# A change to a kernel

A Trainium2 kernel in Tile. Each change is traced through the code before it is run; then its result is given, and at the end why.

## The inputs

From the reference program:

~~~python
D_MODEL = 1024
BATCH = 1
SEQ = 2048
DEPTH = 1
D_MIX = 2 * D_MODEL
HEAD_DIM = 64
A_WIDTH = D_MIX // 4
A_HEADS = A_WIDTH // HEAD_DIM
B_WIDTH = D_MIX // 4
B_HEADS = B_WIDTH // HEAD_DIM
C_WIDTH = D_MIX // 2
C_HEADS = C_WIDTH // HEAD_DIM
CONV_A_WIDTH = 31
GMLP_CHUNK = 128
SSM_STATE = 128
SSM_GROUPS = 2
SSM_CONV = 4
SSD_CHUNK = 128
D_CONV_C = C_WIDTH + 2 * SSM_GROUPS * SSM_STATE
D_IN_PROJ = 2 * A_WIDTH + 2 * B_WIDTH + C_WIDTH + D_CONV_C + C_HEADS
D_FF = 4 * D_MODEL
EPS = 1e-5
kernel_name = "hybrid_conv_gmlp_ssd_trunk"
_first_inputs = setup_inputs
_narrow_inputs = setup_inputs
~~~

The reference program's inputs, by name, type and shape:

~~~text
x: float32 [1, 2048, 1024]
norm1_g: float32 [1, 1024]
w_in: float32 [1, 1024, 4624]
conv_a_w: float32 [1, 31, 512]
conv_a_b: float32 [1, 512]
ln_a_g: float32 [1, 512]
ln_a_b: float32 [1, 512]
ln_b_g: float32 [1, 512]
ln_b_b: float32 [1, 512]
w_spatial: float32 [1, 8, 128, 128]
b_spatial: float32 [1, 8, 128]
conv_c_w: float32 [1, 4, 1536]
conv_c_b: float32 [1, 1536]
dt_bias: float32 [1, 16]
a_log: float32 [1, 16]
d_skip: float32 [1, 16]
norm_c_g: float32 [1, 1024]
w_out: float32 [1, 2048, 1024]
norm2_g: float32 [1, 1024]
w_ff1: float32 [1, 1024, 4096]
w_ff2: float32 [1, 4096, 1024]
final_g: float32 [1024]
~~~

## The kernel

This version passes the check below. Parts that the changes do not touch are left out, as marked.

~~~python
from contextlib import ExitStack
import concourse.bass as bass
import concourse.tile as tile
from concourse import mybir
from concourse.masks import make_identity
from concourse._compat import with_exitstack
F32 = mybir.dt.float32
F32R = mybir.dt.float32r
AF = mybir.ActivationFunctionType
ALU = mybir.AluOpType
PSUM = bass.MemoryType.PSUM
DRAM = bass.MemoryType.DRAM
P = 128
S = 2048
D = 1024
T = 1024
NHALF = S // T
NB = T // 512
KT = D // P
NCH = T // P
EPS = 1e-5
A_OFF, U_OFF, V_OFF, Z_OFF, X_OFF, DT_OFF = 0, 1024, 1536, 2048, 3072, 4608
TAPS_A = 31
TAPS_C = 4
FB = 2
ORDER = ("a0 x8 x10 d0 x0 x1 a1 x2 x3 z0 z1 z2 z3 s0 a2 x9 x11 x4 x5 z4 a3 x6 x7 b0 b1 z5 b2 b3 z6 z7 s1",) * NHALF
RAWB = 4
EVAC, PRI_S, PRI_L, PRI_X = 600, 60, 150, 300
LAG_S, LAG_A1, LAG_A2, LAG_B1, LAG_B2, LAG_N, LAG_DT, LAG_H = 3000, 12000, 5000, 1000, 5000, 5000, 20000, 4000
LAG_I, LAG_E, LAG_X = 16000, 6000, -6000
# ... lines 31 to 37 left out
):
    nc = tc.nc
    x2 = x[0]
    out2 = out[0]
    win, wout, wff1, wff2 = w_in[0], w_out[0], w_ff1[0], w_ff2[0]
    def pool(stack, name, bufs=1, **kw):
        return stack.enter_context(tc.tile_pool(name=name, bufs=bufs, **kw))
    dram = pool(ctx, "dram", space=DRAM)
    y_d = [dram.tile([2 * D, T], F32, name=f"y_d{h}") for h in range(NHALF)]
    xbc_d = [dram.tile([1536, T], F32, name=f"xbc_d{h}") for h in range(NHALF)]
    zs_d = [dram.tile([D, T], F32, name=f"zs_d{h}") for h in range(NHALF)]
    acs_d = [dram.tile([P, P], F32, name=f"acs_d{h}") for h in range(NHALF)]
    x1_d = [dram.tile([T, D], F32, name=f"x1_d{h}") for h in range(NHALF)]
    h2_d = [dram.tile([D, T], F32, name=f"h2_d{h}") for h in range(NHALF)]
    const = pool(ctx, "const")
    opnd = pool(ctx, "opnd", bufs=KT * NB)
    mixers = ctx.enter_context(ExitStack())
    constm = pool(mixers, "constm")
    ssd = pool(mixers, "ssd", bufs=2, reuse_waits="tile")
    ph2 = ctx.enter_context(ExitStack())
    wp = pool(ph2, "wp", bufs=2, side="right", reuse_waits="tile")
    ph1 = ctx.enter_context(ExitStack())
    cv = pool(ph1, "cv", bufs=2, side="right", reuse_waits="tile")
    psb_stack = ctx.enter_context(ExitStack())
    psb = pool(psb_stack, "psb", bufs=2, space=PSUM)
    psa_stack = ctx.enter_context(ExitStack())
    psa = pool(psa_stack, "psa", bufs=2, space=PSUM, side="right")
    def hi_lo(name):
        return (opnd.tile([P, 512], F32R, tag="hi", name=f"hi_{name}"),
                opnd.tile([P, 512], F32R, tag="lo", name=f"lo_{name}"))
    ident = const.tile([P, P], F32, name="ident")
    make_identity(nc, ident)
    mhalf = const.tile([P, 16], F32, name="mhalf")
    nc.vector.memset(mhalf, -0.5)
    vecs = const.tile([P, 56], F32, name="vecs")
    N1, N2, NG, CAB, LAG, LAB, LBG, LBB, CCB = 0, 8, 16, 24, 28, 32, 36, 40, 44
    tri = constm.tile([P, P], F32, name="tri")
# ... lines 75 to 77 left out
    ones = constm.tile([P, P], F32, name="ones")
    nc.vector.memset(ones, 1.0)
    cen = constm.tile([P, P], F32, name="cen")
# ... lines 81 to 84 left out
    avg512 = constm.tile([P, 2], F32, name="avg512")
    nc.vector.memset(avg512, 1.0 / 512)
    caw = constm.tile([P, TAPS_A * 4], F32, name="caw")
    ccw = constm.tile([P, TAPS_C * 12], F32, name="ccw")
    dsk = constm.tile([P, 8], F32, name="dsk")
    dtb = constm.tile([P, 16], F32, name="dtb")
    sel = constm.tile([P, 16], F32, name="sel")
# ... lines 92 to 94 left out
    negA = constm.tile([P, 16], F32, name="negA")
    bsp = constm.tile([P, 4, P], F32, name="bsp")
    wsT = constm.tile([P, 8, P], F32, name="wsT")
    def setup_load(rows):
        st = cv.tile([P, P], F32, tag="sm", name="st", bufs=3)
        for r0, ap, m in rows:
            nc.scalar.dma_start(st[r0:r0 + m, :], ap)
        return st
    def setup_tr(st, n, dst):
        tp = psb.tile([P, 512], F32, tag="tr", name="tp")
        nc.tensor.transpose(out=tp[:, :n], in_=st[:n, :], identity=ident[:n, :n])
        nc.vector.tensor_copy(dst, tp[:, :n])
    def setup_first():
        setup_tr(setup_load([(0, norm1_g[0].rearrange("(r p) -> r p", p=P), 8)]), 8, vecs[:, 0:8])
    def setup_rest():
# ... lines 110 to 118 left out
        dbc = cv.tile([P, 16], F32, tag="v8", name="dbc")
# ... lines 120 to 126 left out
        wsp = cv.tile([P, 8, P], F32, tag="aa", name="wsp", bufs=1)
# ... lines 128 to 136 left out
    def setup_spatial(wsp):
        yield clk.pe + 1500
        for q in range(2):
            tp = psb.tile([P, 512], F32, tag="tr", name="tpw")
# ... lines 141 to 144 left out
        for q in range(2):
            tp = psb.tile([P, 512], F32, tag="tr", name="tpr")
# ... lines 147 to 155 left out
    clk = Clk()
    gens = []
    def V(n, after=0.0):
        clk.dve = max(clk.dve, clk.pe, after) + n / 0.96 + 70
        return clk.dve
    def A(n, after=0.0):
        clk.act = max(clk.act, clk.pe, after) + n / 1.2 + 150
        return clk.act
    def G(n, after=0.0):
        clk.pool = max(clk.pool, clk.pe, after) + n * 2.4 + 200
        return clk.pool
    def pump():
        for _ in range(8):
            moved = False
            for g in list(gens):
                if g[0] <= clk.pe:
                    moved = True
                    try:
                        g[0] = next(g[1])
                    except StopIteration:
                        gens.remove(g)
            if not moved:
                break
    def finish(keys):
        while any(g[2] in keys for g in gens):
            clk.pe = max(clk.pe, min(g[0] for g in gens if g[2] in keys))
            pump()
    def spawn(gen, key):
        gens.append([clk.pe, gen, key])
    def evac():
        return tc.high_priority(offset=EVAC)
    def split_w(pl, src, nk, ncol, tag, name, rk, bufs=2, rbufs=2, rpl=None):
        hi = pl.tile([P, nk, ncol], F32R, tag=tag + "hi", name=f"whi_{name}", bufs=bufs)
        lo = pl.tile([P, nk, ncol], F32R, tag=tag + "lo", name=f"wlo_{name}", bufs=bufs)
        sv = src.rearrange("(k p) c -> p k c", p=P)
        with evac():
            for k0 in range(0, nk, rk):
                raw = (rpl or pl).tile([P, rk, ncol], F32, tag=tag + "raw", name=f"wraw_{name}_{k0}", bufs=rbufs)
                nc.sync.dma_start(raw, sv[:, k0:k0 + rk, :])
                nc.scalar.copy(hi[:, k0:k0 + rk, :], raw)
                nc.vector.tensor_sub(lo[:, k0:k0 + rk, :], raw, hi[:, k0:k0 + rk, :].bitcast(F32))
                A(rk * ncol)
                V(rk * ncol)
        return hi, lo
    def mm3(pairs, n):
        for i, outs in enumerate(pairs):
            for j, (ps, (lh, ll), (rh, rl)) in enumerate(outs):
                nc.tensor.matmul(ps, lh, rh, start=(i == 0 and j == 0), stop=False)
                nc.tensor.matmul(ps, lh, rl, start=False, stop=False)
                nc.tensor.matmul(ps, ll, rh, start=False, stop=(i == n - 1 and j == len(outs) - 1))
                clk.pe += 3 * (109.0 if rh.shape[-1] <= 256 else 216.0)
            if i % 4 == 3:
                pump()
    def load_split(src, name, g=None):
        hi, lo = hi_lo(name)
        raw = const.tile([P, 512], F32, tag="raw", name=f"raw_{name}", bufs=RAWB)
        with evac():
            nc.sync.dma_start(raw, src)
            if g is None:
                nc.scalar.copy(hi, raw)
                nc.vector.tensor_sub(lo, raw, hi.bitcast(F32))
            else:
                nc.scalar.activation(hi, raw, AF.Copy, scale=g)
                nc.vector.scalar_tensor_tensor(lo, raw, g, hi.bitcast(F32), op0=ALU.mult, op1=ALU.subtract)
        A(512)
        V(512)
        return hi, lo
    def rstd_of(ss, n, scale, eps_first=True):
        nc.gpsimd.tensor_scalar(ss, ss, scale, EPS, op0=ALU.mult, op1=ALU.add)
        nc.gpsimd.tensor_tensor(ss, ss, mhalf[:, 0:n], op=ALU.pow)
        clk.pool += n * 170
        return G(n)
    prev = {}
    dts = {}
    ystat = constm.tile([P, NHALF * NCH * 2], F32, name="ystat")
    def ssd_load(h, c, g):
# ... lines 232 to 234 left out
        xch = ssd.tile([P, 6, P], F32, tag="xch", name=f"xch_{u}")
# ... lines 236 to 238 left out
        zs = ssd.tile([P, 4, P], F32, tag="zs", name=f"zs_{u}")
        nc.sync.dma_start(zs, zs_d[h].rearrange("(j p) t -> p j t", p=P)[:, 4 * g:4 * g + 4, tok])
        abc = ssd.tile([P, 8, P], F32, tag="abc", name=f"abc_{u}")
# ... lines 242 to 244 left out
    def ssd_s1(w, old):
# ... lines 246 to 249 left out
        tr = psb.tile([P, 512], F32, tag="tr", name=f"tr_{u}")
        nc.tensor.matmul(tr[:, 0:P], bT, cT, start=True, stop=True)
        nc.tensor.transpose(out=tr[:, P:2 * P], in_=bT, identity=ident)
        tx = psb.tile([P, 512], F32, tag="tr", name=f"tx_{u}")
# ... lines 254 to 258 left out
        cbm = ssd.tile([P, P], F32, tag="cbm", name=f"cbm_{u}")
        nc.vector.tensor_mul(cbm, tr[:, 0:P], tri)
        V(P)
        btok = ssd.tile([P, P], F32, tag="btok", name=f"btok_{u}")
        nc.scalar.copy(btok, tr[:, P:2 * P])
        A(P)
        xdt = ssd.tile([P, 512], F32, tag="xdt", name=f"xdt_{u}")
# ... lines 266 to 269 left out
        dec = ssd.tile([P, 16], F32, tag="dec", name=f"dec_{u}")
# ... lines 271 to 275 left out
        xdec = ssd.tile([P, 512], F32, tag="xdec", name=f"xdec_{u}", bufs=1)
# ... lines 277 to 279 left out
        e_t = ssd.tile([P, 8, P], F32, tag="e", name=f"e_{u}")
# ... lines 281 to 284 left out
        nc.scalar.activation(e_t, e_t, AF.Exp, scale=-1.0)
# ... lines 286 to 288 left out
        if not w["first"]:
            cx = ssd.tile([P, 4, P], F32, tag="cx", name=f"cx_{u}")
# ... lines 291 to 297 left out
    def ssd_s2(w):
        u, g, first, xdt, e_t, cx, xch = w["u"], w["g"], w["first"], w["xdt"], w["e"], w["cx"], w["xch"]
        if not first:
            op = psb.tile([P, 512], F32, tag="st", name=f"op_{u}", bufs=1)
# ... lines 302 to 308 left out
        yp = psb.tile([P, 512], F32, tag="y", name=f"yp_{u}", bufs=1)
# ... lines 310 to 315 left out
        y2 = ssd.tile([P, 4, P], F32, tag="y2", name=f"y2_{u}")
# ... lines 317 to 327 left out
        sq = ssd.tile([P, 4, P], F32, tag="sq", name=f"sq_{u}", bufs=1)
# ... lines 329 to 334 left out
    def ssd_state(w):
        u, g, first = w["u"], w["g"], w["first"]
        if not w["last"]:
            sp = psb.tile([P, 512], F32, tag="st", name=f"sp_{u}", bufs=1)
            nc.tensor.matmul(sp, w["btok"], w["xdec"], start=True, stop=True)
            clk.pe += 858
            if first:
                prev[g] = ssd.tile([P, 512], F32, tag=f"prev{g}", name=f"prev{g}", bufs=1)
# ... lines 343 to 350 left out
    def ssd_s3(w, tr):
        vp = tr[:, 2 * P:2 * P + 2]
        nc.tensor.matmul(vp, w["sq"][:, 0, :], avg512, start=True, stop=True)
        clk.pe += 212
        col = (w["h"] * 2 + w["g"]) * NCH + w["c"]
        nc.scalar.copy(ystat[:, col:col + 1], vp[:, 0:1])
        A(1)
    def ssd_half(h, g):
        units = [(c, g) for c in range(NCH)]
        n = len(units)
        ws = [ssd_load(h, *units[0])]
        yield clk.pe + (LAG_I if g else 6000)
        for i in range(n + 2):
# ... lines 364 to 370 left out
            with tc.high_priority(offset=PRI_S):
                if i < n:
                    ssd_s1(ws[i], old)
                elif old is not None:
                    ssd_s3(old, psb.tile([P, 512], F32, tag="tr", name=f"vp_{old['u']}"))
# ... lines 376 to 378 left out
    halo_a = constm.tile([P, 4, TAPS_A - 1], F32, name="halo_a")
    halo_c = constm.tile([P, 12, TAPS_C - 1], F32, name="halo_c")
    nc.vector.memset(halo_a, 0.0)
    nc.vector.memset(halo_c, 0.0)
    def norm1_load(h, nb, where):
        xs = []
        ss = constm.tile([P, 4], F32, tag="ss", name=f"ss_{h}_{nb}", bufs=2)
        for i, (pl, tag, n, bufs) in enumerate(where):
            r0 = h * T + nb * 512 + i * P
            parts = []
            junk = cv.tile([P, D], mybir.dt.bfloat16, tag="junk", name=f"junk_{h}_{nb}_{i}", bufs=1)
            for c0 in range(0, D, n):
                xt = pl.tile([P, n], F32, tag=tag, name=f"xt_{h}_{nb}_{i}_{c0}", bufs=bufs)
# ... lines 392 to 394 left out
                else:
                    s2 = constm.tile([P, 1], F32, tag="ssb", name=f"ssb_{h}_{nb}_{i}")
# ... lines 397 to 406 left out
    def norm1_tr(hT, xs, nb):
        hT[nb] = []
        for k in range(KT):
# ... lines 410 to 412 left out
            tp = pl.tile([P, 512], F32, tag=tag, name="tpx")
# ... lines 414 to 423 left out
    def proj(hT, w, n):
        if n == 1:
            finish([("h", 1)])
            mid()
        ps = psa.tile([P, 512], F32, tag="mm", name="mm")
        def pairs():
            for k in range(KT):
                while len(hT[n]) < min(KT, k + 3):
                    next(lead)
                yield [(ps, (w[0][:, k, :], w[1][:, k, :]), hT[n][k])]
        mm3(pairs(), KT)
        return ps
    def centred(src, name):
        with tc.high_priority(offset=PRI_L):
            return centred_(src, name)
    def centred_(src, name):
        pc = psa.tile([P, 512], F32, tag="ln", name=f"pc_{name}")
# ... lines 441 to 443 left out
        sq = cv.tile([P, 512], F32, tag="sq", name=f"sq_{name}")
        nc.scalar.activation(sq, pc, AF.Square)
        t = A(512)
        v8 = cv.tile([P, 8], F32, tag="v8", name=f"v8_{name}")
# ... lines 448 to 455 left out
    def gen_a(h, t, ht):
        while a_done[0] < 4 * h + t:
            yield clk.pe + 1000
        acc = cv.tile([P, T], F32, tag="aa", name=f"ca_{h}_{t}", bufs=1)
# ... lines 460 to 469 left out
        for n in range(NB):
# ... lines 471 to 474 left out
            tp = psa.tile([P, 512], F32, tag="ln", name=f"ta_{h}_{t}_{n}")
# ... lines 476 to 478 left out
            yt = cv.tile([P, 512], F32, tag="yt", name=f"ya_{h}_{t}_{n}")
# ... lines 480 to 483 left out
    def seg_a(h, hT, t):
# ... lines 485 to 487 left out
        ht = cv.tile([P, TAPS_A - 1 + T], F32, tag="ha", name=f"ht_{h}_{t}", bufs=2)
# ... lines 489 to 491 left out
        def gate(n):
            pg = proj(hT, wg, n)
            sgs[n] = cv.tile([P, 512], F32, tag="ev", name=f"sg_{h}_{t}_{n}", bufs=3)
            with evac():
                nc.scalar.activation(sgs[n], pg, AF.Sigmoid)
            A(512)
        def value(n):
            pv = proj(hT, wv, n)
            o = TAPS_A - 1 + n * 512
            with evac():
                nc.vector.tensor_mul(ht[:, o:o + 512], pv, sgs[n])
            V(512)
# ... lines 504 to 519 left out
    def gen_b(h, t, n, gv, ug):
# ... lines 521 to 523 left out
        pm = psa.tile([P, 512], F32, tag="ln", name="pm")
# ... lines 525 to 530 left out
        yt = cv.tile([P, 512], F32, tag="yt", name=f"yb_{h}_{t}_{n}")
# ... lines 532 to 538 left out
    def seg_b(h, hT, t):
# ... lines 540 to 542 left out
        for n in range(NB):
            pv = proj(hT, w, n)
            gv = cv.tile([P, 512], F32, tag="gv", name=f"gv_{h}_{t}_{n}", bufs=2)
# ... lines 546 to 550 left out
        for n in range(NB):
            pu = proj(hT, w, n)
            ug = cv.tile([P, 512], F32, tag="ev", name=f"ug_{h}_{t}_{n}", bufs=3)
# ... lines 554 to 556 left out
            spawn(gen_b(h, t, n, gvs[n], ug), ("b", h))
    def gen_x(h, j, cin, acc):
        for k in range(TAPS_C - 1):
            with tc.high_priority(offset=PRI_X):
                nc.vector.scalar_tensor_tensor(acc, cin[:, k:k + T], ccw[:, k * 12 + j:k * 12 + j + 1], acc,
                                               op0=ALU.mult, op1=ALU.add)
            V(T)
            yield clk.dve + LAG_X
        nc.scalar.activation(acc, acc, AF.Silu)
        A(T)
        nc.gpsimd.dma_start(xbc_d[h][j * P:(j + 1) * P, :], acc)
    def seg_x(h, hT, j):
        w = getw()
        for n in range(NB):
            ps = proj(hT, w, n)
            if n == 0:
                cin = cv.tile([P, TAPS_C - 1 + T], F32, tag="big", name=f"cin_{h}_{j}", bufs=4)
                acc = cv.tile([P, T], F32, tag="big", name=f"cc_{h}_{j}", bufs=4)
# ... lines 575 to 585 left out
    def gen_dt(h, drs):
        yield clk.act + 1500
        td = psa.tile([P, 512], F32, tag="ln", name="td")
# ... lines 589 to 592 left out
        sp = constm.tile([P, P], F32, tag="sp", name=f"sp{h}", bufs=2)
        nc.vector.tensor_add(sp.rearrange("p (c h) -> p c h", h=16), td[:, 0:P].rearrange("p (c h) -> p c h", h=16),
                             dtb.unsqueeze(1).to_broadcast([P, 8, 16]))
        e = cv.tile([P, P], F32, tag="sm", name="e", bufs=3)
        nc.scalar.activation(e, sp, AF.Abs)
        nc.scalar.activation(e, e, AF.Exp, scale=-1.0)
        l = cv.tile([P, P], F32, tag="sm", name="l", bufs=3)
        q = cv.tile([P, P], F32, tag="sm", name="q", bufs=3)
# ... lines 601 to 603 left out
        dz = cv.tile([P, P], F32, tag="sm2", name="dz", bufs=1)
# ... lines 605 to 611 left out
        da = cv.tile([P, P], F32, tag="sm", name="da", bufs=3)
# ... lines 613 to 616 left out
        pa = psa.tile([P, 512], F32, tag="ln", name="pa")
        nc.tensor.matmul(pa[:, 0:P], tri, da, start=True, stop=True)
        acs = constm.tile([P, P], F32, tag="acs", name=f"acs{h}", bufs=2)
# ... lines 620 to 622 left out
        pt = psa.tile([P, 512], F32, tag="ln", name="pt")
        nc.tensor.transpose(out=pt[:, 0:P], in_=acs, identity=ident)
        aT = cv.tile([P, P], F32, tag="sm", name="aT", bufs=3)
# ... lines 626 to 628 left out
    def seg_dt(h, hT):
        w = getw()
        drs = []
        for n in range(NB):
            if n == 1:
                finish([("h", 1)])
            ps = psa.tile([P, 512], F32, tag="mm", name="mm")
# ... lines 636 to 642 left out
            dr = cv.tile([P, 512], F32, tag="ev", name=f"dr_{h}_{n}", bufs=3)
# ... lines 644 to 648 left out
    def seg_z(h, hT, j):
        w = getw()
        for n in range(NB):
            ps = proj(hT, w, n)
            if (h, j) == (NHALF - 1, 7):
                zt = ssd.tile([P, 512], F32, tag="e", name=f"zt_{h}_{j}_{n}")
            else:
                zt = cv.tile([P, 512], F32, tag="ev", name=f"zt_{h}_{j}_{n}", bufs=3)
            with evac():
                nc.scalar.activation(zt, ps, AF.Silu)
            A(512)
            nc.gpsimd.dma_start(zs_d[h][j * P:(j + 1) * P, n * 512:n * 512 + 512], zt)
    ctx.enter_context(tc.manual_schedule(engines={mybir.EngineType.PE}))
    def wtile(h, off, t, nm):
        return split_w(wp, win[:, off + t * P:off + (t + 1) * P], KT, P, "w", f"{nm}{h}{t}", 4, 2, 3)
    steps = []
# ... lines 665 to 674 left out
    def prefetch():
        if wq:
            h, off, t, nm = wq.pop(0)
            if nm == "d":
                wd = wp.tile([P, KT, 32], F32, tag="whi", name=f"wdt{h}", bufs=2)
                nc.vector.memset(wd, 0.0)
                nc.sync.dma_start(wd[:, :, 0:16], win[:, off:off + 16].rearrange("(k p) c -> p k c", p=P))
                wpre.append(wd)
            else:
                wpre.append(wtile(h, off, t, nm))
    def getw():
        prefetch()
        return wpre.pop(0)
    mids = []
    def mid():
        while mids:
            mids.pop(0)()
    hTs = [[None, None] for _ in range(NHALF)]
    BIG = [(cv, "big", D, 4)] * 4
# ... lines 694 to 699 left out
    def next_half(h):
        spawn(norm1_tr(hTs[h], xs1, 0), ("h", 0))
    def first_y():
        finish([("a", 0), ("b", 0), ("s", 0)])
        ynext.append([load_y(0, 0, 0), None])
    ynext = []
    def load_y(h, kb, n):
        return [load_split(y_d[h][(kb * 8 + k) * P:(kb * 8 + k + 1) * P, n * 512:n * 512 + 512],
                           f"y{h}{kb}{k}{n}", None if kb == 0 else vecs[:, NG + k:NG + k + 1]) for k in range(8)]
# ... lines 709 to 735 left out
    ph1.close()
    wo = pool(ph2, "wo", bufs=2, side="right", reuse_waits="tile")
    ac = pool(ph2, "ac", bufs=2 * NCH, side="right", reuse_waits="tile")
    r2 = const.tile([P, NHALF * NCH], F32, name="r2")
    ssp = const.tile([P, NHALF * NCH, 4], F32, name="ssp")
    def gen_n2(h, c0, nq, acc):
        nc.sync.dma_start(x1_d[h][c0 * P:(c0 + 2) * P, nq * NQ:(nq + 1) * NQ].rearrange("(c p) d -> p c d", p=P), acc)
        yield clk.dve + LAG_N
        tp = psa.tile([P, 512], F32, tag="ln", name="tn2")
        for kk in range(2):
            for j in range(2):
                nc.tensor.transpose(out=tp[:, (kk * 2 + j) * P:(kk * 2 + j + 1) * P],
                                    in_=acc[:, j, kk * P:(kk + 1) * P], identity=ident)
        clk.pe += 430
        hs = wo.tile([P, 2, 2 * P], F32, tag="hs", name="hs", bufs=2)
        nc.scalar.copy(hs, tp.rearrange("p (k t) -> p k t", k=2))
        A(512)
        nc.gpsimd.dma_start(h2_d[h].rearrange("(k p) t -> p k t", p=P)[:, 2 * nq:2 * nq + 2, c0 * P:(c0 + 2) * P],
                            hs)
        col = h * NCH + c0
        for j in range(2):
            junk = wo.tile([P, NQ], mybir.dt.bfloat16, tag="junk", name="junk2", bufs=2)
            nc.scalar.activation(junk, acc[:, j, :], AF.Square, accum_out=ssp[:, col + j, nq:nq + 1])
            A(NQ)
        if nq == 3:
            rr = r2[:, col:col + 2]
            nc.vector.reduce_sum(rr, ssp[:, col:col + 2, :], axis=mybir.AxisListType.X)
            nc.vector.tensor_scalar(rr, rr, 1.0 / D, EPS, op0=ALU.mult, op1=ALU.add)
            nc.vector.reciprocal(rr, rr)
    NQ = 256
    NF = 4 * D // P
    ffa_stack = ctx.enter_context(ExitStack())
    def load_wo(h, kb, nq):
        return [split_w((wp, wo)[q], wout[kb * D + q * 512:kb * D + (q + 1) * 512, nq * NQ:(nq + 1) * NQ], 4, NQ, "w",
                        f"o{h}{kb}{nq}{q}", 2, 2, 3, wp) for q in range(2)]
    def load_h2(h, n):
        return [load_split(h2_d[h][k * P:(k + 1) * P, n * 512:n * 512 + 512], f"h2_{h}_{k}_{n}",
                           vecs[:, N2 + k:N2 + k + 1]) for k in range(KT)]
# ... lines 774 to 778 left out
    h2T = [[None, None] for _ in range(NHALF)]
    accs = {}
    def load_x(h, nq):
        for c in range(0, NCH, 2):
            a = ac.tile([P, 2, NQ], F32, tag="acc", name=f"x1_{h}_{c}_{nq}")
            nc.sync.dma_start(a, x2[h * T + c * P:h * T + (c + 2) * P, nq * NQ:(nq + 1) * NQ].rearrange(
                "(c p) d -> p c d", p=P))
            accs[h, c, nq] = a
    load_x(0, 0)
    for bi, (h, kb) in enumerate(blocks):
        if kb == 1:
            yr = const.tile([P, 2 * NCH], F32, tag="yr", name=f"yr{h}", bufs=2)
            nc.vector.tensor_copy(yr, ystat[:, h * 2 * NCH:(h + 1) * 2 * NCH])
            rstd_of(yr, 2 * NCH, 1.0)
        if bi == len(blocks) - 1:
            mixers.close()
            psb_stack.close()
            ffa = pool(ffa_stack, "ffa", bufs=2, reuse_waits="tile")
            ps3 = pool(ffa_stack, "ps3", bufs=4, space=PSUM, reuse_waits="tile")
        ynew = [None, None]
        def preload(n):
            if bi + 1 < len(blocks):
                h_, kb_ = blocks[bi + 1]
                if n == 0:
                    finish([("a", h_), ("b", h_)] if kb_ == 0 else [("s", h_)])
                ynew[n] = load_y(h_, kb_, n)
            else:
                h2T[0][n] = load_h2(0, n)
        for nq in range(4):
# ... lines 808 to 814 left out
            def operands(k, c):
                y = ys[c // 4][k]
                ts = slice(c % 4 * P, c % 4 * P + P)
                return (y[0][:, ts], y[1][:, ts]), (w[k // 4][0][:, k % 4, :], w[k // 4][1][:, k % 4, :])
            for c0 in range(0, NCH, 2):
# ... lines 820 to 822 left out
                ps = psa.tile([P, 512], F32, tag="mm", name="mmo")
# ... lines 824 to 829 left out
                else:
                    ps1 = psa.tile([P, 512], F32, tag="mm", name="mmo1")
# ... lines 832 to 845 left out
    w1q = [(h, f) for h in range(NHALF) for f in range(NF)]
    def load_w1(h, f):
        return split_w(ffa, wff1[:, f * P:(f + 1) * P], KT, P, "w1", f"f1_{h}_{f}", 4, 2, 3)
    w1n = load_w1(*w1q.pop(0))
    def ff1(h, f):
        nonlocal w1n
        w = w1n
        if w1q:
            w1n = load_w1(*w1q.pop(0))
        fhi = ffa.tile([P, T], F32R, tag="fhi", name=f"fhi_{h}_{f}", bufs=4)
        flo = ffa.tile([P, T], F32R, tag="flo", name=f"flo_{h}_{f}", bufs=4)
        for n in range(NB):
            sl = slice(n * 512, n * 512 + 512)
            ps = ps3.tile([P, 512], F32, tag="mm", name="f1")
            mm3([[(ps, (w[0][:, k, :], w[1][:, k, :]), h2T[h][n][k])] for k in range(KT)], KT)
            r = ffa.tile([P, 512], F32, tag="r", name="r")
            nc.scalar.activation(r, ps, AF.Relu)
            nc.scalar.activation(r, r, AF.Square)
            nc.scalar.copy(fhi[:, sl], r)
            nc.vector.tensor_sub(flo[:, sl], r, fhi[:, sl].bitcast(F32))
            if f == NF - 1 and h + 1 < NHALF:
                h2T[h + 1][n] = load_h2(h + 1, n)
        return fhi, flo
    head = [ff1(0, f) for f in range(FB)]
    finish([("n", 0), ("n", 1)])
    ph2.close()
    psa_stack.close()
    ffb = pool(ctx, "ffb", bufs=2, side="right", reuse_waits="tile")
    ps4 = pool(ctx, "ps4", bufs=4, space=PSUM, side="right", reuse_waits="tile")
    def ff2(h, fb, fts, accs):
        last = fb == NF // FB - 1
        w2 = [split_w(ffb, wff2[fb * FB * P:(fb + 1) * FB * P, nh * 512:nh * 512 + 512], FB, 512, "w2",
                      f"f2_{h}_{fb}_{nh}", FB) for nh in range(2)]
        for i in range(2 * NCH):
            c, nh = (i // 2, i % 2) if last else (i % NCH, i // NCH)
            w, ts, cs = w2[nh], slice(c * P, c * P + P), slice(nh * 512, nh * 512 + 512)
            ps = ps4.tile([P, 512], F32, tag="mm2", name="f2")
            mm3([[(ps, (fts[k][0][:, ts], fts[k][1][:, ts]), (w[0][:, k, :], w[1][:, k, :]))] for k in range(FB)],
                FB)
            with evac():
                nc.vector.scalar_tensor_tensor(accs[c][:, cs], ps, r2[:, h * NCH + c:h * NCH + c + 1], accs[c][:, cs],
                                               op0=ALU.mult, op1=ALU.add)
            if last:
                if nh == 0:
                    ss = const.tile([P, 2], F32, tag="ss2", name="ss3", bufs=2)
                junk = ffb.tile([P, 512], mybir.dt.bfloat16, tag="junk", name="junk3", bufs=2)
                nc.scalar.activation(junk, accs[c][:, cs], AF.Square, scale=D ** -0.5, accum_out=ss[:, nh:nh + 1])
                if nh == 1:
                    nc.gpsimd.tensor_scalar(ss[:, 1:2], ss[:, 1:2], ss[:, 0:1], EPS, op0=ALU.add, op1=ALU.add)
                    nc.gpsimd.tensor_tensor(ss[:, 1:2], ss[:, 1:2], mhalf[:, 0:1], op=ALU.pow)
                    for c0 in (0, 512):
                        o = accs[c][:, c0:c0 + 512]
                        nc.vector.scalar_tensor_tensor(o, o, ss[:, 1:2], fg[:, c0:c0 + 512], op0=ALU.mult, op1=ALU.mult)
                        nc.sync.dma_start(out2[h * T + c * P:h * T + (c + 1) * P, c0:c0 + 512], o)
    fg = ffb.tile([P, D], F32, name="fg", bufs=1)
    nc.sync.dma_start(fg, final_g.partition_broadcast(P))
    pending = None
    for h in range(NHALF):
        accs = []
        for c in range(NCH):
            a = ffb.tile([P, D], F32, tag="acc", name=f"fa_{h}_{c}", bufs=NCH)
            nc.sync.dma_start(a, x1_d[h][c * P:(c + 1) * P, :])
            accs.append(a)
        for fb in range(NF // FB):
            if h == 0 and fb == 0:
                pending = (0, 0, head, accs)
                continue
            cur = []
            for i in range(FB):
                cur.append(ff1(h, fb * FB + i))
                if i == (FB - 1 if fb == NF // FB - 1 else 0):
                    ff2(*pending)
            pending = (h, fb, cur, accs)
    ff2(*pending)
_INS = ['x', 'norm1_g', 'w_in', 'conv_a_w', 'conv_a_b', 'ln_a_g', 'ln_a_b', 'ln_b_g', 'ln_b_b',
        'w_spatial', 'b_spatial', 'conv_c_w', 'conv_c_b', 'dt_bias', 'a_log', 'd_skip', 'norm_c_g',
        'w_out', 'norm2_g', 'w_ff1', 'w_ff2', 'final_g']
_OUTS = [((1, S, D), 'float32')]
def kernel(**inputs):
# ... lines 925 to 931 left out
    for name in _INS:
        a = _np.ascontiguousarray(inputs[name])
        arrays[f"in_{name}_dram"] = a
        args.append(nc.dram_tensor(f"in_{name}_dram", a.shape, _mybir.dt.from_np(a.dtype), kind="ExternalInput").ap())
    for i, (shape, dtype) in enumerate(_OUTS):
        dt = _mybir.dt.from_np(_np.dtype(dtype))
        args.append(nc.dram_tensor(f"out_{i}_dram", shape, dt, kind="ExternalOutput").ap())
# ... lines 939 to 944 left out
~~~

## The check

Each version is built for the chip and then run in the instruction-level simulator with its race detector on. The run must end, and the outputs must be finite and agree with the reference within bounds. A version can fail by a data race, a semaphore race, a deadlock, NaN or inf, wrong values, a read of memory that it has not written, or a refusal by the build. The simulator fills memory that was never written with NaN and refuses most reads of bytes that still belong to an earlier tile. Tile gives a tile its slot at its first write; tiles of one tag take their slots in the order in which the code first writes them, while other ready work may be reordered; a deadlock over slots is found when the kernel is built.

## Change 1, to the kernel above

~~~diff
--- before.py
+++ after.py
@@ -748,7 +748,9 @@
                                     in_=acc[:, j, kk * P:(kk + 1) * P], identity=ident)
         clk.pe += 430
         hs = wo.tile([P, 2, 2 * P], F32, tag="hs", name="hs", bufs=2)
-        nc.scalar.copy(hs, tp.rearrange("p (k t) -> p k t", k=2))
+        for kk in range(2):
+            nc.scalar.activation(hs[:, kk, :], tp[:, kk * 2 * P:(kk + 1) * 2 * P], AF.Copy,
+                                 scale=vecs[:, N2 + 2 * nq + kk:N2 + 2 * nq + kk + 1])
         A(512)
         nc.gpsimd.dma_start(h2_d[h].rearrange("(k p) t -> p k t", p=P)[:, 2 * nq:2 * nq + 2, c0 * P:(c0 + 2) * P],
                             hs)
@@ -764,19 +766,87 @@
             nc.vector.reciprocal(rr, rr)
     NQ = 256
     NF = 4 * D // P
-    ffa_stack = ctx.enter_context(ExitStack())
+    NP = 7
+    NPAIR = NF // 2
+    t_d = [dram.tile([4, D // 2, 512], F32, name=f"t_d{h}") for h in range(NHALF)]
+    f_d = [dram.tile([NP, 2 * D, 512], F32, name=f"f_d{h}") for h in range(NHALF)]
+    w2t_d = dram.tile([4, 2 * D, D // 2], F32, name="w2t_d")
+    TI = {1: 0, 3: 1, 4: 2, 6: 3}
+    def prep_x(h):
+        for k in range(4):
+            b = []
+            for kk, th in ((k, 0), (k, 1), (k + 4, 0), (k + 4, 1)):
+                r = ffa.tile([P, 512], F32, tag="raw", name=f"xb_{h}_{kk}_{th}", bufs=8)
+                nc.sync.dma_start(r, h2_d[h][kk * P:(kk + 1) * P, th * 512:th * 512 + 512])
+                b.append(r)
+            sums4(b, t_d[h], k, f"x{h}{k}", nc.gpsimd)
+    def sums4(b, dst, k, nm, eng):
+        b11, b12, b21, b22 = b
+        t = [ffa.tile([P, 512], F32, tag="s", name=f"t{q}_{nm}", bufs=4) for q in range(4)]
+        nc.gpsimd.tensor_sub(t[1], b12, b11)
+        eng.tensor_sub(t[0], b22, t[1])
+        nc.gpsimd.tensor_sub(t[2], b22, b12)
+        nc.gpsimd.tensor_sub(t[3], b21, t[0])
+        for q in range(4):
+            nc.sync.dma_start(dst[q, k * P:(k + 1) * P, :], t[q])
+        return t
+    def split_to(raw, hi, lo):
+        nc.scalar.copy(hi, raw)
+        nc.vector.tensor_sub(lo, raw, hi.bitcast(F32))
+    XS = {}
+    def load_xi(h, q):
+        pl, bufs = (opnd, KT * NB) if q < 4 else (xb[0], 12)
+        out_ = []
+        for k in range(4):
+            hi = pl.tile([P, 512], F32R, tag="hi", name=f"xhi_{h}_{q}_{k}", bufs=bufs)
+            lo = pl.tile([P, 512], F32R, tag="lo", name=f"xlo_{h}_{q}_{k}", bufs=bufs)
+            raw = const.tile([P, 512], F32, tag="raw", name=f"xr_{h}_{q}_{k}", bufs=RAWB)
+            if q in TI:
+                src = t_d[h][TI[q], k * P:(k + 1) * P, :]
+            else:
+                kk, th = {0: (k, 0), 2: (k + 4, 0), 5: (k + 4, 1)}[q]
+                src = h2_d[h][kk * P:(kk + 1) * P, th * 512:th * 512 + 512]
+            with evac():
+                nc.sync.dma_start(raw, src)
+                split_to(raw, hi, lo)
+            out_.append((hi, lo))
+        XS[h, q] = out_
+    WR, WS = {}, {}
+    def load_w1(h, j):
+        blk = {}
+        for c in range(2):
+            for kh in range(2):
+                r = ffa.tile([P, 4, P], F32, tag="raw", name=f"w1_{h}_{j}_{c}{kh}", bufs=8)
+                nc.sync.dma_start(r, wff1[kh * 512:kh * 512 + 512, (2 * j + c) * P:(2 * j + c + 1) * P].rearrange(
+                    "(k p) c -> p k c", p=P))
+                blk[c, kh] = r
+        a11, a12, a21, a22 = blk[0, 0], blk[0, 1], blk[1, 0], blk[1, 1]
+        s1, s2, s3, s4 = [ffa.tile([P, 4, P], F32, tag="s", name=f"ws{q}_{h}_{j}", bufs=4) for q in range(4)]
+        nc.gpsimd.tensor_add(s1, a21, a22)
+        nc.gpsimd.tensor_sub(s2, s1, a11)
+        nc.gpsimd.tensor_sub(s3, a11, a21)
+        nc.gpsimd.tensor_sub(s4, a12, s2)
+        WR[h, j] = [a11, s2, a12, s1, s3, s4, a22]
+    def split_w1(h, j, q):
+        hi = ffa.tile([P, 4, P], F32R, tag="hi", name=f"w1hi_{h}_{j}_{q}", bufs=5)
+        lo = ffa.tile([P, 4, P], F32R, tag="lo", name=f"w1lo_{h}_{j}_{q}", bufs=5)
+        split_to(WR[h, j][q], hi, lo)
+        WS[h, j, q] = (hi, lo)
+    def mm3c(ps, pairs, start, stop=True):
+        for i, ((lh, ll), (rh, rl)) in enumerate(pairs):
+            last = stop and i == len(pairs) - 1
+            nc.tensor.matmul(ps, lh, rh, start=start and i == 0, stop=False, skip_group_check=True)
+            nc.tensor.matmul(ps, lh, rl, start=False, stop=False, skip_group_check=True)
+            nc.tensor.matmul(ps, ll, rh, start=False, stop=last, skip_group_check=True)
+            clk.pe += 3 * 227.0
     def load_wo(h, kb, nq):
         return [split_w((wp, wo)[q], wout[kb * D + q * 512:kb * D + (q + 1) * 512, nq * NQ:(nq + 1) * NQ], 4, NQ, "w",
                         f"o{h}{kb}{nq}{q}", 2, 2, 3, wp) for q in range(2)]
-    def load_h2(h, n):
-        return [load_split(h2_d[h][k * P:(k + 1) * P, n * 512:n * 512 + 512], f"h2_{h}_{k}_{n}",
-                           vecs[:, N2 + k:N2 + k + 1]) for k in range(KT)]
     ys = ynext[0]
     blocks = [(h, kb) for h in range(NHALF) for kb in range(2)]
     wq2 = [(h, kb, nq) for h, kb in blocks for nq in range(4)]
     wn = load_wo(*wq2.pop(0))
     ys[1] = load_y(0, 0, 1)
-    h2T = [[None, None] for _ in range(NHALF)]
     accs = {}
     def load_x(h, nq):
         for c in range(0, NCH, 2):
@@ -793,8 +863,10 @@
         if bi == len(blocks) - 1:
             mixers.close()
             psb_stack.close()
-            ffa = pool(ffa_stack, "ffa", bufs=2, reuse_waits="tile")
-            ps3 = pool(ffa_stack, "ps3", bufs=4, space=PSUM, reuse_waits="tile")
+            ffa = pool(ctx, "ffa", bufs=2, reuse_waits="tile")
+            ps3 = pool(ctx, "ps3", bufs=4, space=PSUM, reuse_waits="tile")
+            finish([("n", 0)])
+            prep_x(0)
         ynew = [None, None]
         def preload(n):
             if bi + 1 < len(blocks):
@@ -803,7 +875,8 @@
                     finish([("a", h_), ("b", h_)] if kb_ == 0 else [("s", h_)])
                 ynew[n] = load_y(h_, kb_, n)
             else:
-                h2T[0][n] = load_h2(0, n)
+                for q in (2 * n, 2 * n + 1):
+                    load_xi(0, q)
         for nq in range(4):
             w = wn
             if wq2:
@@ -843,80 +916,219 @@
                     spawn(gen_n2(h, c0, nq, acc), ("n", h))
         preload(1)
         ys = ynew
-    w1q = [(h, f) for h in range(NHALF) for f in range(NF)]
-    def load_w1(h, f):
-        return split_w(ffa, wff1[:, f * P:(f + 1) * P], KT, P, "w1", f"f1_{h}_{f}", 4, 2, 3)
-    w1n = load_w1(*w1q.pop(0))
-    def ff1(h, f):
-        nonlocal w1n
-        w = w1n
-        if w1q:
-            w1n = load_w1(*w1q.pop(0))
-        fhi = ffa.tile([P, T], F32R, tag="fhi", name=f"fhi_{h}_{f}", bufs=4)
-        flo = ffa.tile([P, T], F32R, tag="flo", name=f"flo_{h}_{f}", bufs=4)
-        for n in range(NB):
-            sl = slice(n * 512, n * 512 + 512)
-            ps = ps3.tile([P, 512], F32, tag="mm", name="f1")
-            mm3([[(ps, (w[0][:, k, :], w[1][:, k, :]), h2T[h][n][k])] for k in range(KT)], KT)
-            r = ffa.tile([P, 512], F32, tag="r", name="r")
-            nc.scalar.activation(r, ps, AF.Relu)
-            nc.scalar.activation(r, r, AF.Square)
-            nc.scalar.copy(fhi[:, sl], r)
-            nc.vector.tensor_sub(flo[:, sl], r, fhi[:, sl].bitcast(F32))
-            if f == NF - 1 and h + 1 < NHALF:
-                h2T[h + 1][n] = load_h2(h + 1, n)
-        return fhi, flo
-    head = [ff1(0, f) for f in range(FB)]
-    finish([("n", 0), ("n", 1)])
-    ph2.close()
-    psa_stack.close()
-    ffb = pool(ctx, "ffb", bufs=2, side="right", reuse_waits="tile")
-    ps4 = pool(ctx, "ps4", bufs=4, space=PSUM, side="right", reuse_waits="tile")
-    def ff2(h, fb, fts, accs):
-        last = fb == NF // FB - 1
-        w2 = [split_w(ffb, wff2[fb * FB * P:(fb + 1) * FB * P, nh * 512:nh * 512 + 512], FB, 512, "w2",
-                      f"f2_{h}_{fb}_{nh}", FB) for nh in range(2)]
-        for i in range(2 * NCH):
-            c, nh = (i // 2, i % 2) if last else (i % NCH, i // NCH)
-            w, ts, cs = w2[nh], slice(c * P, c * P + P), slice(nh * 512, nh * 512 + 512)
-            ps = ps4.tile([P, 512], F32, tag="mm2", name="f2")
-            mm3([[(ps, (fts[k][0][:, ts], fts[k][1][:, ts]), (w[0][:, k, :], w[1][:, k, :]))] for k in range(FB)],
-                FB)
+    LEADW, LEAD1, LEADX, LEAD2 = 6, 3, 5, 2
+    seq1 = [(h, j, q) for h in range(NHALF) for j in range(NPAIR) for q in range(NP)]
+    bank, st = {}, {}
+    xb, fwp, ps4 = [], [], []
+    def ahead1(n):
+        for m, f in ((n + LEADW, load_w1), (n + LEAD1, split_w1)):
+            if 0 <= m < len(seq1):
+                h, j, q = seq1[m]
+                if f is split_w1:
+                    f(h, j, q)
+                elif q == 0:
+                    f(h, j)
+        if 0 <= n + LEADX < len(seq1):
+            h, j, q = seq1[n + LEADX]
+            if h > 0 and j == 0:
+                load_xi(h, q)
+    def relu2(src, nm):
+        f = fwp[0].tile([P, 512], F32, tag="ft", name=f"f_{nm}", bufs=5)
+        r = fwp[0].tile([P, 512], F32, tag="r", name=f"r_{nm}", bufs=2)
+        nc.scalar.activation(r, src, AF.Relu)
+        nc.scalar.activation(f, r, AF.Square)
+        return f
+    def ff1(n):
+        h, j, q = seq1[n]
+        nm = f"{h}_{j}"
+        if q in (0, 1, 4):
+            pp, tag = (ps4[0], "mm2") if q == 4 else (ps3, "mm")
+            bank["ababcbc"[q]] = pp.tile([P, 512], F32, tag=tag, name=f"f1{q}_{nm}")
+        ps = bank["ababcbc"[q]]
+        w = WS.pop((h, j, q))
+        mm3c(ps, [((w[0][:, k, :], w[1][:, k, :]), XS[h, q][k]) for k in range(4)], q in (0, 1, 4))
+        def acc(tag):
+            st[tag] = ffa.tile([P, 512], F32, tag=tag, name=f"{tag}_{nm}", bufs=2)
+            return st[tag]
+        def store(i, t):
+            nc.sync.dma_start(f_d[h][i, j * P:(j + 1) * P, :], t)
+        def fsum(i):
+            return fwp[0].tile([P, 512], F32, tag="fs", name=f"fs{i}_{nm}", bufs=4)
+        with evac():
+            if q == 0:
+                nc.scalar.copy(acc("p1"), ps)
+            elif q == 1:
+                nc.vector.tensor_add(acc("u2"), st["p1"], ps)
+            elif q == 2:
+                st["f11"] = relu2(ps, "a" + nm)
+            elif q == 3:
+                nc.vector.tensor_add(acc("v"), st["p1"], ps)
+            else:
+                t = st[("v", "p1", "u2")[q - 4]]
+                nc.vector.tensor_add(t, t, ps)
+        if q == 2:
+            store(0, st["f11"])
+        elif q == 4:
+            st["f22"] = relu2(st["v"], "b" + nm)
+            store(6, st["f22"])
+        elif q == 5:
+            f11, f22, f21 = st["f11"], st["f22"], relu2(st["p1"], "c" + nm)
+            s1, s2, s3 = fsum(0), fsum(1), fsum(2)
+            nc.gpsimd.tensor_add(s1, f21, f22)
+            nc.gpsimd.tensor_sub(s2, s1, f11)
+            nc.gpsimd.tensor_sub(s3, f11, f21)
+            store(3, s1)
+            store(1, s2)
+            store(4, s3)
+            st["s2"] = s2
+        elif q == 6:
+            f12 = relu2(st["u2"], "d" + nm)
+            store(2, f12)
+            s4 = fsum(3)
+            nc.gpsimd.tensor_sub(s4, f12, st["s2"])
+            store(5, s4)
+    for n in range(-LEADW, 0):
+        ahead1(n)
+    xbs = ctx.enter_context(ExitStack())
+    for n in range(len(seq1)):
+        if n == 2:
+            finish([("n", 0), ("n", 1)])
+            ph2.close()
+            psa_stack.close()
+            xb.append(pool(xbs, "xb", bufs=12, side="right", reuse_waits="tile"))
+            fwp.append(pool(xbs, "fw", bufs=2, side="right", reuse_waits="tile"))
+            ps4.append(pool(ctx, "ps4", bufs=4, space=PSUM, side="right", reuse_waits="tile"))
+            for q in (4, 5, 6):
+                load_xi(0, q)
+        ahead1(n)
+        ff1(n)
+    xbs.close()
+    f2p = pool(ctx, "f2p", side="right", reuse_waits="tile")
+    seq2 = [(h, q, k) for h in range(NHALF) for q in range(NP) for k in range(NPAIR)]
+    AB = {}
+    def raw2(nm, src):
+        r = ffa.tile([P, 512], F32, tag="raw", name=nm, bufs=8)
+        nc.sync.dma_start(r, src)
+        return r
+    def w2_block(kh, dh, j, nm):
+        return raw2(f"w2_{nm}_{kh}{dh}", wff2[(2 * j + kh) * P:(2 * j + kh + 1) * P, dh * 512:dh * 512 + 512])
+    def ahead2(u):
+        if u >= len(seq2):
+            return
+        h, q, k = seq2[u]
+        nm = f"{h}_{q}_{k}"
+        ra = const.tile([P, 512], F32, tag="raw", name=f"fr_{nm}", bufs=RAWB)
+        nc.sync.dma_start(ra, f_d[h][q, k * P:(k + 1) * P, :])
+        tsl = slice(k * P, (k + 1) * P)
+        def sm(i):
+            return ffa.tile([P, 512], F32, tag="s", name=f"w2t{i}_{nm}", bufs=4)
+        if q in (0, 2, 5):
+            rb = w2_block(*{0: (0, 0), 2: (1, 0), 5: (1, 1)}[q], k, nm)
+        elif h > 0 or q == 3:
+            rb = raw2(f"w2t_{nm}", w2t_d[TI[q], tsl, :])
+        elif q == 1:
+            b11, b12, b22 = w2_block(0, 0, k, nm), w2_block(0, 1, k, nm), w2_block(1, 1, k, nm)
+            t1, rb = sm(1), sm(0)
+            nc.gpsimd.tensor_sub(t1, b12, b11)
+            nc.vector.tensor_sub(rb, b22, t1)
+            nc.sync.dma_start(w2t_d[1, tsl, :], t1)
+        elif q == 4:
+            b12, b22 = w2_block(0, 1, k, nm), w2_block(1, 1, k, nm)
+            rb = sm(2)
+            nc.gpsimd.tensor_sub(rb, b22, b12)
+        else:
+            b21, t2 = w2_block(1, 0, k, nm), raw2(f"w2t_{nm}", w2t_d[0, tsl, :])
+            rb = sm(3)
+            nc.gpsimd.tensor_sub(rb, b21, t2)
+        if h == 0 and q in (1, 4, 6):
+            nc.sync.dma_start(w2t_d[TI[q], tsl, :], rb)
+        ab = []
+        for i, r in enumerate((ra, rb)):
+            pl, bufs, sfx = (ffa, 5, "") if i == 0 or u < 2 else (f2p, 5, "2")
+            hi = pl.tile([P, 512], F32R, tag="hi" + sfx, name=f"f2hi{i}_{nm}", bufs=bufs)
+            lo = pl.tile([P, 512], F32R, tag="lo" + sfx, name=f"f2lo{i}_{nm}", bufs=bufs)
+            split_to(r, hi, lo)
+            ab.append((hi, lo))
+        AB[u] = ab
+    fg = f2p.tile([P, D], F32, name="fg", bufs=1)
+    nc.sync.dma_start(fg, final_g.partition_broadcast(P))
+    banks, acc2, ss = {}, {}, {}
+    def x1_in(h, th, dh, c):
+        t = f2p.tile([P, 512], F32, tag="xin", name=f"xin_{h}_{th}{dh}{c}", bufs=4)
+        r0 = (th * 4 + c) * P
+        nc.sync.dma_start(t, x1_d[h][r0:r0 + P, dh * 512:dh * 512 + 512])
+        return t
+    def r2_of(h, th, c):
+        i = h * NCH + th * 4 + c
+        return r2[:, i:i + 1]
+    def residual(t, h, th, dh, c):
+        nc.vector.scalar_tensor_tensor(t, t, r2_of(h, th, c), x1_in(h, th, dh, c), op0=ALU.mult, op1=ALU.add)
+    def squares(t, h, th, dh, c):
+        if (h, th, c) not in ss:
+            ss[h, th, c] = f2p.tile([P, 2], F32, tag="ss3", name=f"ss_{h}_{th}{c}", bufs=10)
+        junk = f2p.tile([P, 512], mybir.dt.bfloat16, tag="junk", name=f"junk_{h}_{th}{dh}{c}", bufs=2)
+        nc.scalar.activation(junk, t, AF.Square, scale=D ** -0.5, accum_out=ss[h, th, c][:, dh:dh + 1])
+    def final(h, th, c, halves):
+        s_ = ss[h, th, c]
+        nc.gpsimd.tensor_scalar(s_[:, 1:2], s_[:, 1:2], s_[:, 0:1], EPS, op0=ALU.add, op1=ALU.add)
+        nc.gpsimd.tensor_tensor(s_[:, 1:2], s_[:, 1:2], mhalf[:, 0:1], op=ALU.pow)
+        r0 = h * T + (th * 4 + c) * P
+        for dh in (0, 1):
+            o = halves[dh]
+            nc.vector.scalar_tensor_tensor(o, o, s_[:, 1:2], fg[:, dh * 512:dh * 512 + 512],
+                                           op0=ALU.mult, op1=ALU.mult)
+            nc.sync.dma_start(out2[r0:r0 + P, dh * 512:dh * 512 + 512], o)
+    def evict2(h, q):
+        for c in range(4):
+            ps = banks["ababcbc"[q]][c]
+            nm = f"{h}_{c}"
+            def acc(tag):
+                acc2[tag, c] = f2p.tile([P, 512], F32, tag="acc2", name=f"{tag}2_{nm}", bufs=17)
+                return acc2[tag, c]
+            p1, u2, v = (acc2.get((t, c)) for t in ("p1", "u2", "v"))
             with evac():
-                nc.vector.scalar_tensor_tensor(accs[c][:, cs], ps, r2[:, h * NCH + c:h * NCH + c + 1], accs[c][:, cs],
-                                               op0=ALU.mult, op1=ALU.add)
-            if last:
-                if nh == 0:
-                    ss = const.tile([P, 2], F32, tag="ss2", name="ss3", bufs=2)
-                junk = ffb.tile([P, 512], mybir.dt.bfloat16, tag="junk", name="junk3", bufs=2)
-                nc.scalar.activation(junk, accs[c][:, cs], AF.Square, scale=D ** -0.5, accum_out=ss[:, nh:nh + 1])
-                if nh == 1:
-                    nc.gpsimd.tensor_scalar(ss[:, 1:2], ss[:, 1:2], ss[:, 0:1], EPS, op0=ALU.add, op1=ALU.add)
-                    nc.gpsimd.tensor_tensor(ss[:, 1:2], ss[:, 1:2], mhalf[:, 0:1], op=ALU.pow)
-                    for c0 in (0, 512):
-                        o = accs[c][:, c0:c0 + 512]
-                        nc.vector.scalar_tensor_tensor(o, o, ss[:, 1:2], fg[:, c0:c0 + 512], op0=ALU.mult, op1=ALU.mult)
-                        nc.sync.dma_start(out2[h * T + c * P:h * T + (c + 1) * P, c0:c0 + 512], o)
-    fg = ffb.tile([P, D], F32, name="fg", bufs=1)
-    nc.sync.dma_start(fg, final_g.partition_broadcast(P))
-    pending = None
-    for h in range(NHALF):
-        accs = []
-        for c in range(NCH):
-            a = ffb.tile([P, D], F32, tag="acc", name=f"fa_{h}_{c}", bufs=NCH)
-            nc.sync.dma_start(a, x1_d[h][c * P:(c + 1) * P, :])
-            accs.append(a)
-        for fb in range(NF // FB):
-            if h == 0 and fb == 0:
-                pending = (0, 0, head, accs)
-                continue
-            cur = []
-            for i in range(FB):
-                cur.append(ff1(h, fb * FB + i))
-                if i == (FB - 1 if fb == NF // FB - 1 else 0):
-                    ff2(*pending)
-            pending = (h, fb, cur, accs)
-    ff2(*pending)
+                if q == 0:
+                    nc.scalar.copy(acc("p1"), ps)
+                elif q == 1:
+                    nc.vector.tensor_add(acc("u2"), p1, ps)
+                elif q == 2:
+                    o = acc("o")
+                    nc.vector.scalar_tensor_tensor(o, ps, r2_of(h, 0, c), x1_in(h, 0, 0, c),
+                                                   op0=ALU.mult, op1=ALU.add)
+                elif q == 3:
+                    nc.vector.tensor_add(acc("v"), p1, ps)
+                else:
+                    t, th = ((v, 1), (p1, 0), (u2, 1))[q - 4]
+                    nc.vector.scalar_tensor_tensor(t, ps, r2_of(h, th, c), t, op0=ALU.mult, op1=ALU.add)
+            if q == 1:
+                residual(acc2["u2", c], h, 1, 0, c)
+            elif q == 2:
+                squares(acc2["o", c], h, 0, 0, c)
+            elif q == 3:
+                residual(acc2["v", c], h, 1, 1, c)
+                residual(p1, h, 0, 1, c)
+            elif q == 4:
+                squares(v, h, 1, 1, c)
+            elif q == 5:
+                squares(p1, h, 0, 1, c)
+                final(h, 0, c, (acc2["o", c], p1))
+            elif q == 6:
+                squares(u2, h, 1, 0, c)
+                final(h, 1, c, (u2, v))
+    for u in range(LEAD2):
+        ahead2(u)
+    for u, (h, q, k) in enumerate(seq2):
+        ahead2(u + LEAD2)
+        if k == 0 and q in (0, 1, 4):
+            pp, tag = (ps4[0], "mm2") if q == 1 else (ps3, "mm")
+            banks["abxxc"[q]] = [pp.tile([P, 512], F32, tag=tag, name=f"f2{q}_{h}_{c}") for c in range(4)]
+        (ah, al), b_ = AB.pop(u)
+        for c in range(4):
+            ts = slice(c * P, c * P + P)
+            ps = banks["ababcbc"[q]][c]
+            mm3c(ps, [((ah[:, ts], al[:, ts]), b_)], k == 0 and q in (0, 1, 4), k == NPAIR - 1)
+        if k == NPAIR - 1:
+            evict2(h, q)
 _INS = ['x', 'norm1_g', 'w_in', 'conv_a_w', 'conv_a_b', 'ln_a_g', 'ln_a_b', 'ln_b_g', 'ln_b_b',
         'w_spatial', 'b_spatial', 'conv_c_w', 'conv_c_b', 'dt_bias', 'a_log', 'd_skip', 'norm_c_g',
         'w_out', 'norm2_g', 'w_ff1', 'w_ff2', 'final_g']
~~~

### Trace

1. The diff, hunk by hunk.
 - `gen_n2`: the plain copy of `tp` into `hs` becomes two activations with `scale=vecs[:, N2 + 2 * nq + kk...]`.
 - Helpers: new DRAM tiles `t_d[h]`, `f_d[h]`, `w2t_d`. `prep_x`, `sums4`, `load_xi`, `load_w1`, `split_w1`, `mm3c` are added with `ffa` tags raw 8, s 4, hi/lo 5. `load_h2` and `h2T` go.
 - Last block: `ffa` and `ps3` open on `ctx`; `finish([("n", 0)])` and `prep_x(0)` follow.
 - `preload`: the last block calls `load_xi(0, q)` for two q per n.
 - First layer: a loop over `seq1` with seven products per feature pair, banks "ababcbc", and pools `xb`, `fw`, `ps4`.
 - Second layer: pool `f2p`, `seq2`, `ahead2`, `evict2`, final norm.

2. `gen_n2`. `tp` holds [kk][token 256], and `tp[:, kk*256:(kk+1)*256]` goes to `hs[:, kk, :]`. The DMA writes blocks `2 * nq:2 * nq + 2`, so block 2nq+kk takes gain column N2+2nq+kk: nq=0 takes 8 and 9, nq=3 takes 14 and 15. ScalarE may read PSUM with a [P,1] SBUF scale. The gain formerly applied in `load_h2` is applied exactly once here.

3. Does the seven-product scheme give the right first layer? `sums4` makes t1=b12-b11, t0=b22-t1, t2=b22-b12, t3=b21-t0. `WR` is a11, s2, a12, s1, s3, s4, a22. `TI` pairs q=1 with t0, q=3 with t1, q=4 with t2 and q=6 with t3; q=0, 2, 5 take b11, b21, b22. Bank a: P(q0), then +P(q2), giving f11. Bank b: s2·t0, +s1·t1, +s4·b22. Bank c: s3·t2, +a22·t3. The evictions give v = P0+b(q1,q3)+P(q4), the (2,2) block. p1 = P0+b(q1,q3,q5) is features 0, tokens 1, and u2 = P0+P1+c is features 1, tokens 0. Those are the correct Winograd sums, the sign of t3 included.

4. Does a bank keep its partial sum across an eviction? `mm3c` starts only for q in (0, 1, 4) at i=0; q=3 resumes bank b with start=False. The Trainium skill's PSUM page says that engine reads leave the written bits alone and that a synchronised read of a partial sum is allowed. Each running bank is its own [P,512] tile, so another group's start clears a different bank. Tile orders the q=1 read before the q=3 write.

5. Pools and order at the transition. At n=0 and 1 only `ps3` and `ffa` are used; `relu2` first needs `fwp[0]` at q=2, and the `n == 2` branch opens it before `ff1(2)`. q=4 needs `ps4[0]` and `xb[0]`, both open by then. `load_xi` with q<4 never evaluates `xb[0]`. For PSUM, `ps3` 4 banks plus `psa` 4, later `ps4` 4, makes 8 at most.

6. Slots in the first layer. `load_w1` for pair j+1 runs at n=7j+1. Pair j's s4 is split at n=7j+2 and a22 at n=7j+3. The four raws of j+1 fit beside those of j in 8. The new s4 waits for the split of the old s4, which needs only a free hi/lo slot; with lead 3 at most four pairs are live out of 5. The wait ends through ScalarE, VectorE and earlier matmuls. `XS[1,0]` is written at n=107, after its old reader at n=105; q=4 goes in at n=111, after its reader at 109. No cycle appears.

7. SBUF growth per partition. Old `ffa`: 32 KiB for hi/lo, 6 raw, 32 for fhi/flo, 4 for r, about 74. New: 16 raw, 8 s, 20 hi/lo, 12 accumulators, 56. Old `ffb` was about 62; now `xb` 48 plus `fw` 22 is 70, later replaced by `f2p` at about 68. The sum of both sides falls.

8. Who writes `t_d` before `load_xi` reads it, for h=0? `prep_x(0)` runs in block 3 after `finish([("n", 0)])`, and those generators write all of `h2_d[0]`. Its k loop of 0 to 3 writes `dst[q, k * P:(k + 1) * P, :]` for four q, all 512 rows. The loads of q=1 and q=3 come in `preload` behind it; q=4 and q=6 come at n==2. Half 0 is covered.

9. And for h=1? `seq1` reaches (1, 0, q) at n=112..118. `ahead1(n)` has `if h > 0 and j == 0: load_xi(h, q)`, so n=107 loads q=0 from `h2_d[1]`, which `finish([("n", 0), ("n", 1)])` has completed. At n=108 it loads q=1: `src = t_d[h][TI[q], k * P:(k + 1) * P, :]`, that is `t_d[1][0, ...]`. The only writer of a `t_d` is the `dst[...]` DMA in `sums4`, reached only from `prep_x`. The only call of `prep_x` is `prep_x(0)`, before the `preload` of the last block. Neither `ahead1`, the `n == 2` branch nor `ff1` calls it with 1. Could an omitted line do it? Those lines are unchanged from a version that had no `prep_x`, so they cannot. Thus `t_d[1]` is read at q=1, 3, 4 and 6 with no write anywhere, and Tile, which places a tile at its first write, never gives it one.

10. Remaining places: the second layer. `store` puts f11, s2, f12, s1, s3, s4, f22 into f_d rows 0 to 6; `f21` is p1 (tokens 1, features 0), as the left operand needs. `w2_block` rows `(2 * j + kh) * P` match the feature pairing. In half 0, `w2t_d[1]` and `[0]` are stored at q=1 before the reads at q=3 and q=6; `[2]` and `[3]` at q=4 and q=6 before half 1. This scratch is complete, unlike `t_d[1]`.

11. `evict2`: u2 gets its residual for (1,0) at q=1, v for (1,1) and p1 for (0,1) at q=3, after v has read the raw p1. Later products are scaled by the matching `r2_of`. Sixteen accumulators are live against 17 slots, and 8 `ss3` tiles per half against 10. Bank group c takes over a's four `ps3` slots after q=2 is evicted.

12. Weighing. The algebra, banks, slots and space close. The one certain fault, on every schedule, is the load of `t_d[1]`, a scratch tile with no writer. The symptom would be NaN in half 1 if the read were let through, but the unwritten read comes before any such arithmetic. The forecast is that the version is rejected for reading memory never written.

Verdict before the run: it reads memory that it has not written, or goes out of bounds (chance of passing: 3 in 100).

### Result

The version produced NaN or inf.

~~~text
NonfiniteError: t_d1_8402 has 65536 nan elements, 100%
~~~

## Trying a fix

Step 9 found this fault: `t_d1_8402` is `t_d[1]`, which only `prep_x` can write. The 65536 NaN elements are one 128 × 512 block, 100% unwritten. Repair needs `prep_x(1)` after `finish` and before n=108; n=8, just ahead of pair 2's weights, suits the shared slots.

~~~diff
--- before.py
+++ after.py
@@ -1001,4 +1001,6 @@
             for q in (4, 5, 6):
                 load_xi(0, q)
+        if n == 8:
+            prep_x(1)
         ahead1(n)
         ff1(n)
~~~

The call writes all four sums of half 1 from the finished `h2_d[1]`, long before `load_xi(1, 1)` at n=108. It adds no tile size. The risk is slots: 16 more `raw` and 16 more `s` tiles pass through 8 and 4 buffers, waiting for pair 1's splits, some later in the code. Those splits need only matmuls through n=8, not half 1's sums, so no cycle appears. A fault hidden in half 1 or the second layer remains possible. Chance of passing: 82 in 100.

The patched version passed the check.

The run confirms, in the simulator only, that one `prep_x(1)` at n=8 cures the fault, since the patched version was not run on a chip; that its 16 `raw` and 16 `s` tiles pass through the shared slots without deadlock is shown when the kernel is built. It keeps the seven-product scheme. It gives up some freedom of order: all four k blocks stand ahead of pair 2's `load_w1`, whose tiles queue behind them. No second place needs mending.

## Why change 1 failed

The rule that decides is that scratch indexed by half needs a writer for each half that a later loop reads. It follows from the code and the stated NaN fill. Before the change, both halves read `h2_d[h]` through `load_h2`, and `gen_n2` wrote that tile for each half. A chip would be harmed too: four of the second half's seven products would take whatever DRAM held, with no error needed.

The trace in hindsight. Step 9 reached the cause, a missing `prep_x(1)`, but the predicted kind of failure was wrong. Step 12's "rejected for reading memory never written" is false: the check reported NaN. Step 9's "never gives it one" is false: the tile was placed and its contents were read.

Step 7 is false twice. "32 KiB for hi/lo" is 16, since `split_w` gets `bufs` 2, so old `ffa` is 58, not 74. "The sum of both sides falls" is then wrong: 58 + 62 = 120 against 56 + 70 = 126, a rise of 6 KiB. The patched version shows that it fits.

Its pass also bears out steps 3 to 6 on products, banks and slots. The verdict rested on no guess at a left-out line.

To carry over. When a change adds DRAM scratch per half and a preparing function with a half argument, list that function's calls against every half that a later loop loads; an unwritten scratch tile may surface as NaN at the load rather than as a refused read.
